# A change to a kernel

A Trainium2 kernel in Tile. Each change is traced through the code before it is run; then its result is given, and at the end why.

## The inputs

From the reference program:

~~~python
D_MODEL = 2048
BATCH = 1
SEQ = 512
DEPTH = 2
D_MIX = D_MODEL
HEAD_DIM = 128
N_HEADS_A = 8
N_HEADS_B = 8
D_A = N_HEADS_A * HEAD_DIM
D_B = N_HEADS_B * HEAD_DIM
IDX_HEADS = 16
IDX_DIM = 64
TOPK_MAX = 256
Q_BLOCK = 128
RET_CHUNK = 128
N_BUCKETS = 32
MAX_EXACT = 16
MAX_DISTANCE = 128
ROPE_BASE = 10000.0
EPS = 1e-6
IN_SIZES = (D_A, HEAD_DIM, HEAD_DIM, D_A, IDX_HEADS * IDX_DIM, IDX_DIM, IDX_HEADS, D_B, D_B, D_B, D_B)
N_IN = 2 * D_A + 2 * HEAD_DIM + IDX_HEADS * IDX_DIM + IDX_DIM + IDX_HEADS + 4 * D_B
kernel_name = "hymba_dsa_retnet_hybrid"
_drawn_inputs = setup_inputs
def setup_inputs(seed: int = 0) -> dict:
    key = jax.random.key(seed)
    ks = jax.random.split(key, 12)
    f32 = jnp.float32
    x = jax.random.normal(ks[0], (BATCH, SEQ, D_MODEL), f32)
    c = jax.random.normal(ks[1], (BATCH, D_MODEL), f32)
    positions = jnp.broadcast_to(jnp.arange(SEQ, dtype=jnp.int32)[None, :], (BATCH, SEQ))
    rel_bias = 0.5 * jax.random.normal(ks[2], (N_BUCKETS, N_HEADS_A), f32)
    norm_gain = 1.0 + 0.05 * jax.random.normal(ks[3], (DEPTH, D_MODEL), f32)
    w_mod = 0.5 * D_MODEL ** -0.5 * jax.random.normal(ks[4], (DEPTH, D_MODEL, 3 * D_MODEL), f32)
    b_mod = 0.02 * jax.random.normal(ks[5], (DEPTH, 3 * D_MODEL), f32)
    w_in = D_MODEL ** -0.5 * jax.random.normal(ks[6], (DEPTH, D_MODEL, N_IN), f32)
    q_norm_gain = 1.0 + 0.05 * jax.random.normal(ks[7], (DEPTH, HEAD_DIM), f32)
    k_norm_gain = 1.0 + 0.05 * jax.random.normal(ks[8], (DEPTH, HEAD_DIM), f32)
    ret_norm_gain = 1.0 + 0.05 * jax.random.normal(ks[9], (DEPTH, D_B), f32)
    w_out = D_MIX ** -0.5 * jax.random.normal(ks[10], (DEPTH, D_MIX, D_MODEL), f32)
    return {"x": x, "c": c, "positions": positions, "rel_bias": rel_bias,
            "norm_gain": norm_gain, "w_mod": w_mod, "b_mod": b_mod, "w_in": w_in,
            "q_norm_gain": q_norm_gain, "k_norm_gain": k_norm_gain,
            "ret_norm_gain": ret_norm_gain, "w_out": w_out}
def setup_inputs(seed=0):
    import zlib
    import numpy as np
    out = dict(_drawn_inputs(seed))
    spreads = {}
    factors = {'rel_bias': 3.762,
     'norm_gain': 2.748,
     'b_mod': 2.718,
     'q_norm_gain': 8.0,
     'k_norm_gain': 8.0,
     'ret_norm_gain': 5.435}
    for name, (base, spread) in spreads.items():
        noise = np.random.default_rng([zlib.crc32(name.encode()), seed]).standard_normal(out[name].shape)
        drawn = base * np.exp(spread * noise) if base else spread * noise
        out[name] = __import__('jax').numpy.asarray(drawn.astype(out[name].dtype))
    for name, factor in factors.items():
        out[name] = (out[name] * factor).astype(out[name].dtype)
    return out
~~~

## The kernel

This version passes the check below. Parts that the changes do not touch are left out, as marked.

~~~python
import math
from collections import deque
from contextlib import ExitStack
import numpy as np
import concourse.bass as bass
import concourse.tile as tile
from concourse import mybir
from concourse._compat import with_exitstack
F32 = mybir.dt.float32
F32R = mybir.dt.float32r
BF = mybir.dt.bfloat16
I32 = mybir.dt.int32
AF = mybir.ActivationFunctionType
OP = mybir.AluOpType
PSUM = bass.MemoryType.PSUM
DRAM = bass.MemoryType.DRAM
AX = mybir.AxisListType
P = 128
T = 512
NB = T // P
D = 2048
KT = D // P
DEPTH = 2
HA = 8
HB = 8
N_IN = 7504
QA, KA, VA, GA, QI, KI, WI, QB, KB, VB, GB = (
    0, 1024, 1152, 1280, 2304, 3328, 3392, 3408, 4432, 5456, 6480)
EPS = 1e-6
NEG = -1e30
REPL = -3e38
TOPK = 128
QT0 = TOPK
GBUFS = 28
BUD = 4.0
MWBUFS = 2
MODN = [{"QA": 0.5, "GA": 1.0, "GB": 1.5, "OUT": 1.65}, {"QA": 1.0, "GA": 1.0}]
DEBUG = False
PLAN = [("S", 0, 0), ("E", 4, 0, 2, 2, 0, 0), ("E", 5, 0, 2, 2, 0, 0), ("S", 0, 1), ("E", 4, 0, 2, 2, 0, 1), ("E", 5, 0, 2, 2, 0, 1),
        ("E", 0, 0, 2, 2, 0), ("E", 1, 0, 2, 2, 0), ("E", 2, 0, 2, 2, 0), ("E", 3, 0, 2, 2, 0),
        ("E", 6, 0, 4, 2, 0), ("E", 7, 0, 4, 2, 0), ("S", 1, 0), ("E", 6, 0, 4, 2, 1), ("E", 7, 0, 4, 2, 1), ("S", 1, 1),
        ("E", 4, 2, 6, 2, 0), ("E", 5, 2, 6, 2, 0), ("E", 4, 2, 6, 2, 1), ("E", 5, 2, 6, 2, 1), ("S", 2),
        ("E", 0, 2, 6, 4, 0), ("E", 1, 2, 6, 4, 0), ("E", 2, 2, 8, 3, 0), ("E", 2, 2, 8, 3, 1), ("E", 3, 2, 8, 3, 0),
        ("E", 3, 2, 8, 3, 1), ("S", 3), ("E", 6, 4, 12, 4, 0), ("E", 7, 4, 12, 4, 0), ("S", 4), ("E", 6, 4, 12, 4, 1),
        ("E", 7, 4, 12, 4, 1), ("S", 5), ("E", 4, 6, 12, 3, 0), ("E", 4, 6, 12, 3, 1), ("E", 5, 6, 12, 3, 0),
        ("E", 5, 6, 12, 3, 1), ("S", 6), ("S", 7)]
NE = 8
EARLY = [max(it[3] for it in PLAN if it[0] == "E" and it[1] == i) for i in range(NE)]
RMOD = 4.0
RBIAS, KBIAS = 7.0, 7
REST = [(0, 2, k) for k in range(16)] + [(1, q, k) for k in range(16) for q in (0, 1)] + [(1, 2, k) for k in range(16)]
HVA = 0
M0AHEAD = 4
MX0 = 2
KS = ((0, 1, 2, 3, 8, 9, 12, 13), (4, 5, 6, 7, 10, 11, 14, 15))
WA = 24
AT = {7: [("head", 0, 4), ("head", 4, 8), ("warm", 48)]}
AT_H = 8
AFTER = (0, 2, 1)
WB = 60
WK = 4
NEU = 0
EG = (1, 2, 3, 4, 5, 6, 12, 13)
SUMS = (7, 15)
LOADS = [("x", 0, 8), ("m", 0, 2), ("x", 8, 16), ("m", 0, 4), ("c", 0, 1), ("m", 0, 8), ("c", 1, 3)]
RATE = 390.0
T0, M1 = 28.8, 23.0
CLOCKS = {"SP": 27.0, "ACT": T0 + 1.2, "DVE": T0 + 1.5, "PE": T0}
WB0 = 4
WB1 = 16
WB2 = 14
C_ID, C_C, C_CAUS, C_INV, C_THR, C_BLK, C_ONE, C_END = 0, 128, 144, 272, 273, 274, 278, 406
C_BM, C_NG, C_RG, C_QG, C_KG, C_RB, C_RS, C_TOP, C_ALL = 406, 502, 534, 550, 552, 554, 562, 570, 571
def shape_constants():
    cst = np.zeros((P, C_END), np.float32)
    cst[:, C_ID:C_ID + P] = np.eye(P, dtype=np.float32)
    q = np.arange(P)
    cst[:, C_CAUS:C_CAUS + P] = np.where(q[None, :] <= q[:, None], 0.0, NEG)
    half = 64
    inv = np.power(10000.0, -np.arange(half, dtype=np.float64) / half).astype(np.float32)
    cst[:, C_INV] = np.concatenate([inv, inv])
    thr = [-3e38] + [float(r) for r in range(1, 17)]
    for k in range(1, 16):
        thr.append(float(math.ceil(16.0 * 2.0 ** (3.0 * k / 16.0) - 1e-9)))
    cst[:, C_THR] = np.tile((np.array(thr, np.float64) - 0.5).astype(np.float32), 4)
    for t in range(4):
        cst[32 * t:32 * t + 32, C_BLK + t] = 1.0
    cst[:, C_ONE:C_ONE + P] = 1.0
    dec = np.zeros((HB, P, T), np.float32)
    f = np.arange(T)[None, :] - np.arange(P)[:, None]
    for h in range(HB):
        lg = math.log1p(-2.0 ** (-5.0 - h))
        dec[h] = np.where(f >= 0, np.exp(lg * np.maximum(f, 0)) * P ** -0.5, 0.0)
    dec = np.concatenate([dec, dec[:, :, :256], np.zeros((HB, P, P), np.float32), dec[:, :, :P]], axis=2)
    return cst, dec
def laid_out(host):
    cst, dec = shape_constants()
    prm = np.zeros((P, C_ALL - C_END), np.float32)
    def put(c0, rows):
        prm[:, c0 - C_END:c0 - C_END + rows.shape[0]] = rows.T
    cst[:, C_C:C_C + KT] = host["c"].reshape(KT, P).T
    put(C_BM, host["b_mod"].reshape(DEPTH * 3 * KT, P))
    put(C_NG, host["norm_gain"].reshape(DEPTH * KT, P))
    put(C_RG, host["ret_norm_gain"].reshape(DEPTH * HB, P))
    put(C_QG, host["q_norm_gain"])
    put(C_KG, host["k_norm_gain"])
    rel = host["rel_bias"]
    put(C_RB, np.tile(rel, (4, 1)).T)
    put(C_RS, np.tile(np.concatenate([np.zeros_like(rel[:1]), rel[:31]]), (4, 1)).T)
    put(C_TOP, np.tile(rel[31], 16)[None])
    seq = [(0, q, k) for k in range(KT) for q in (0, 1)] + REST
    head = host["w_mod"][0].reshape(KT, P, 3, KT, P)[:, :, :2, 0].transpose(1, 0, 2, 3).reshape(P, 2, D)
    mod = np.stack([head[:, 0], head[:, 1]] + [host["w_mod"][l][:, q * D + P * k:q * D + P * (k + 1)].T for l, q, k in seq[2:]])
    wo = host["w_out"][1].reshape(KT, P, 8, 256)[[k for s in KS for k in s]].reshape(4, 4, P, 8, 256).transpose(3, 0, 2, 1, 4).reshape(8, 4, P, 1024)
    return {"xt": np.ascontiguousarray(host["x"].reshape(T, D).T), "positions": host["positions"].reshape(T),
            "wmod": mod, "w_in": host["w_in"], "w_out": host["w_out"][0], "w_out1": np.ascontiguousarray(wo),
            "const": np.concatenate([cst, prm], axis=1), "decay": dec}
class Group:
    def __init__(self, W, cols, kper, kind, nt, act, evac, pool="pj", pre=None, post=None, name="", kr=(0, KT), t0=0):
        self.t0 = t0
        self.W, self.cols, self.kper, self.kind, self.nt = W, cols, kper, kind, nt
        self.act, self.evac, self.pool, self.pre, self.post, self.name = act, evac, pool, pre, post, name
        self.N = sum(w for _, w in cols)
        self.k0, self.k1 = kr
        self.nch = (self.k1 - self.k0) // kper
        self.ps = None
class Product:
    def __init__(self, W, parts, form, act, done, pre=None, name="PROD"):
        self.W, self.parts, self.form, self.act = W, parts, form, act
        self.done, self.pre, self.name = done, pre, name
        self.post, self.nch = None, 2
@with_exitstack
def hybrid_trunk(ctx, tc, xt, positions, wmod, w_in, w_out, w_out1, cst_d, dec_d, out):
    nc = tc.nc
    arena = ctx.enter_context(tc.tile_pool(name="arena", bufs=1))
    ring = ctx.enter_context(tc.tile_pool(name="ring", bufs=3))
    gen = ctx.enter_context(tc.tile_pool(name="gen", bufs=GBUFS))
    small = ctx.enter_context(tc.tile_pool(name="small", bufs=1))
    psum = ctx.enter_context(tc.tile_pool(name="psum", bufs=4, space=PSUM))
    dram = ctx.enter_context(tc.tile_pool(name="dram", bufs=1, space=DRAM))
    ctx.enter_context(tc.manual_schedule(engines={mybir.EngineType.Pool}))
    mm = nc.tensor.matmul
    act = nc.scalar.activation
    stt = nc.vector.scalar_tensor_tensor
    tt = nc.vector.tensor_tensor
    ts = nc.vector.tensor_scalar
    dma = nc.sync.dma_start
    adma = nc.scalar.dma_start
    def G(name, dt=F32):
        return gen.tile([P, T], dt, name=name, tag="g")
    def MW(dt=F32):
        return gen.tile([P, D], dt, name="mw", tag="mw", bufs=MWBUFS)
    def PX(name):
        return psum.tile([P, T], F32, name=name, tag="px")
    def A(i, name, dt=F32):
        return arena.tile([P, T], dt, name=name, tag=f"A{i}")
    def sm(name, n, tag=None, bufs=1, dt=F32):
        return small.tile([P, n], dt, name=name, tag=tag or name, bufs=bufs)
    def f(a):
        return a.bitcast(F32)
    def transposed(o, i, idn):
        nc.tensor.transpose(o, i, idn)
    cst = sm("cst", C_ALL)
    posi = gen.tile([P, T], I32, name="posi", tag="g")
# ... lines 165 to 175 left out
    xs_d = [xt.rearrange("(k p) t -> k p t", p=P), dram.tile([KT, P, T], F32, name="xs1")]
    bias_d = dram.tile([NB, P, HA, T], F32, name="bias_d")
    cs = sm("cs", KT)
    cb = sm("cb", D)
    gqk = [sm(f"gqk{l}", 1) for l in range(DEPTH)]
    def bm(l, o, n):
        return cst[:, C_BM + 3 * KT * l + o:C_BM + 3 * KT * l + o + n]
    def ng(l, o, n):
        return cst[:, C_NG + KT * l + o:C_NG + KT * l + o + n]
    MD = [sm(f"md{l}", 3 * KT) for l in range(DEPTH)]
    MB = [sm(f"mb{l}", 3 * KT) for l in range(DEPTH)]
# ... lines 187 to 191 left out
    def mod_col(l, q, k):
        n = 2 * k + q if q < 2 else 2 * KT + k
        return MD[l][:, n:n + 1]
    tasks = deque()
    flags = set()
    def spawn(g):
        tasks.append(g)
# ... lines 199 to 212 left out
    def need(flag):
        n = 0
        while flag not in flags:
            n += 1
            assert n < 10000 and tasks, flag
            fill(1e9)
        if n:
            print("drained for", flag, n)
# ... lines 221 to 224 left out
    def block(g, ch, part):
        s, c0 = part
        return g.W[c0 // 256, 2 * s + ch].rearrange("p (k n) -> p k n", n=256)
    def load_product(i):
        g, ch = stream[i]
        parts = list(g.parts)
        if g.form == "plain":
            wf[i] = ring.tile([P, 1024], F32, name="wf", tag="wf")
# ... lines 233 to 246 left out
    def load_chunk(i):
        g, ch = stream[i]
        if isinstance(g, Product):
            return load_product(i)
        t = G("wf") if i in EG else ring.tile([P, 1024], F32, name="wf", tag="wf")
        v = t[:, :g.kper * g.N].rearrange("p (k n) -> p k n", n=g.N)
        o = 0
        for c0, w in g.cols:
            src = g.W[(g.k0 + ch * g.kper) * P:(g.k0 + (ch + 1) * g.kper) * P, c0:c0 + w]
            dma(v[:, :, o:o + w], src.rearrange("(k p) n -> p k n", p=P))
            o += w
        wf[i] = t
    extra = {}
    def split_hi(i):
        g, ch = stream[i]
        for t, c in extra.pop(i, ()):
            tt(wf[i][:, c], wf[i][:, c], t, op=OP.add)
        n, slot = (1024, i % 4) if isinstance(g, Product) else (g.kper * g.N, 0)
        h = form["x"][:, :1024] if slot == 3 else G("wh", F32R) if i in EG else ring.tile([P, 1024], F32R, name="wh", tag="wh")
        act(h[:, :n], wf[i][:, :n], AF.Copy)
        whl[i] = h
    def split_lo(i):
        g, ch = stream[i]
        n, slot = (1024, i % 4) if isinstance(g, Product) else (g.kper * g.N, 0)
        lo = form["x"][:, 1024:] if slot == 3 else G("wl", F32R) if i in EG else ring.tile([P, 1024], F32R, name="wl", tag="wl")
        tt(lo[:, :n], wf.pop(i)[:, :n], f(whl[i][:, :n]), op=OP.subtract)
        whl[i] = (whl[i], lo)
# ... lines 274 to 286 left out
    def step(budget=3.0, modn=2):
# ... lines 288 to 294 left out
        st["mod"] += modn
        state["gate"] = f(whl[max(whl)][1][:, :1])
        while st["mod"] >= 1.0:
            st["mod"] -= 1.0
# ... lines 299 to 308 left out
    def product_mm(i):
        g, ch = stream[i]
        wh, wl = whl.pop(i)
        if ch == 0:
            g.ps = [psum.tile([P, T], F32, name=f"pj{n}", tag=t) for n, t in enumerate(("pj", "px"))]
        for n in range(2):
            q = g.ps[n][:, :256]
            for kk in range(4):
                ah, al = g.act(4 * ch + kk)
                o = 256 * kk + n * P
                s0, s1 = ch == 0 and kk == 0, ch == 1 and kk == 3
                mm(q, wh[:, o:o + P], ah, start=s0, stop=False)
                mm(q, wl[:, o:o + P], ah, start=False, stop=False)
                mm(q, wh[:, o:o + P], al, start=False, stop=s1)
        if ch == 1:
            g.done([q[:, :256] for q in g.ps])
    def chunk_mm(i, only=None, late=None):
        g, ch = stream[i]
        if isinstance(g, Product):
            return product_mm(i)
        if g.ps is None:
            g.ps = [psum.tile([P, T], F32, name=f"pj{n}", tag=g.pool) for n in range(g.nt)]
        end = only is None or only == g.kper - 1
        last = end and ch == g.nch - 1
        wh, wl = whl.pop(i) if end else whl[i]
        def low(n, k, o, s1):
            ah, al = g.act(k)
            if g.kind == "t":
                mm(g.ps[n][:, g.t0:], wh[:, o + n * P:o + (n + 1) * P], al[:, g.t0:], start=False, stop=s1)
            else:
                mm(g.ps[n][:, :g.N], al[:, n * P:(n + 1) * P], wh[:, o:o + g.N], start=False, stop=s1)
        def high(n, k, o, s0):
            ah, al = g.act(k)
            if g.kind == "t":
                q, o = g.ps[n][:, g.t0:], o + n * P
                mm(q, wh[:, o:o + P], ah[:, g.t0:], start=s0, stop=False)
                mm(q, wl[:, o:o + P], ah[:, g.t0:], start=False, stop=False)
            else:
                q = g.ps[n][:, :g.N]
                mm(q, ah[:, n * P:(n + 1) * P], wh[:, o:o + g.N], start=s0, stop=False)
                mm(q, ah[:, n * P:(n + 1) * P], wl[:, o:o + g.N], start=False, stop=False)
        ks = [(g.k0 + ch * g.kper + kk, kk * g.N) for kk in (range(g.kper) if only is None else (only,))]
        if only is not None:
            for n in range(g.nt):
                high(n, *ks[0], ks[0][0] == g.k0)
        for n in range(g.nt):
            for k, o in ks:
                if only is None:
                    high(n, k, o, k == g.k0)
                low(n, k, o, k == g.k1 - 1)
            if last:
                if late is None:
                    g.evac(n, g.ps[n])
                else:
                    late.append((g.evac, n, g.ps[n]))
        if last:
            g.ps = None
    def mod_add(l, q, k, w, lo=0, hi=D):
        init = mpart["t"] if lo else 0.0
        a = mod_col(l, q, k)
        if hi < D:
            a = mpart["t"] = sm("mp", 1, bufs=4)
        if "gate" in state:
            nc.gpsimd.tensor_copy(a, state["gate"])
        nc.vector.tensor_tensor_reduce(w[:, lo:hi], w[:, lo:hi], cb[:, lo:hi], scale=ng(l, k, 1) if q == 1 else 1.0,
                                       scalar=init, op0=OP.mult, op1=OP.add, accum_out=a)
    def mod_end(l, a, n):
        tt(MD[l][:, a:a + n], MD[l][:, a:a + n], MB[l][:, a:a + n], op=OP.add)
# ... lines 377 to 380 left out
    def mod0_loads(lim=None):
        while m0["load"] < len(steps0):
            n = m0["load"]
            b, lo, hi = steps0[n]
            done = steps0[m0["add"]][0] if m0["add"] < len(steps0) else 2 * KT
            if lim is not None and n >= lim or b >= done + M0AHEAD:
                break
            if lo == 0:
# ... lines 389 to 396 left out
                else:
                    m0_tile[b] = arena.tile([P, D], F32, name="mw0", tag=f"HP{k[1]}")
# ... lines 399 to 401 left out
    def mod0_add():
        n = m0["add"]
        mod0_loads(n + 1)
        b, lo, hi = steps0[n]
        mod_add(0, b % 2, b // 2, m0_tile[b], lo, hi)
        end = b % 2 == 1 and hi == D
        if end:
            mod_end(0, b - 1, 2)
        m0["add"] += 1
        return b // 2, end
    def mod_rest():
        tiles = {}
        def load(j, lo):
            if j < len(REST):
                if lo == 0:
                    tiles[j] = MW()
                dma(tiles[j][:, lo:lo + D // 2], wmod[2 * KT + j][:, lo:lo + D // 2])
# ... lines 419 to 431 left out
    HP = {}
    def HLT(k, name):
        if k % 2 == 0:
            HP[k // 2] = arena.tile([P, 4 * T], F32R, name=name, tag=f"HP{k // 2}")
        o = 2 * T * (k % 2)
        t = HP[k // 2][:, o:o + 2 * T]
        return t[:, :T], t[:, T:]
    def make_h(l, k, xt, rstd):
        u = G("u")
        hh, hl = HLT(k, "h")
        for c, r in zip(HALF, rstd) if isinstance(rstd, list) else [(slice(0, T), rstd)]:
            stt(u[:, c], xt[:, c], mod_col(l, 1, k), r, op0=OP.mult, op1=OP.mult)
            act(hh[:, c], u[:, c], AF.Identity, bias=mod_col(l, 0, k))
        for c in HALF if isinstance(rstd, list) else [slice(0, T)]:
            stt(hl[:, c], u[:, c], mod_col(l, 0, k), f(hh[:, c]), op0=OP.add, op1=OP.subtract)
        Hh[k], Hl[k] = hh, hl
    def put_y(k, yt, n=T):
        hh, hl = HLT(k, "y")
        act(hh[:, :n], yt[:, :n], AF.Copy)
        tt(hl[:, :n], yt[:, :n], f(hh[:, :n]), op=OP.subtract)
        Hh[k], Hl[k] = hh, hl
    def hact(k):
        return Hh[k], Hl[k]
    def add_sq(ssq, xt, k):
        if k == 0:
            act(ssq, xt, AF.Square)
        else:
            q = G("sq")
            act(q, xt, AF.Square)
            tt(ssq, ssq, q, op=OP.add)
    wz = sm("wz", P, dt=BF)
    nc.vector.memset(wz, 0.0)
    def warm(n, on=None, ps=None):
        if n:
            ps = PX("pw") if ps is None else ps
            if on is not None:
                mm(ps[:, P:P + 1], ones, on, start=True, stop=True)
            for _ in range(n):
                mm(ps[:, :P], wz, wz, start=True, stop=True)
    HALF = (slice(0, T // 2), slice(T // 2, T))
    def rstd_col(pss, n, tag="px", fill=0):
        r = sm("rcol", NB)
        nc.vector.tensor_reduce(r, pss[:, :n].rearrange("p (k j) -> p j k", j=NB), axis=AX.X, op=OP.add)
        act(r, r, AF.Sqrt, bias=eps, scale=1.0 / D)
        nc.vector.reciprocal(r, r)
        if fill:
            fill()
        state["prb"] = []
        for c in HALF:
            pb = psum.tile([P, T], F32, name="prb", tag=tag)[:, c]
            for j in range(2):
                n = c.start // P + j
                mm(pb[:, j * P:(j + 1) * P], r[:, n:n + 1].to_broadcast([P, P]), ident, start=True, stop=True)
            state["prb"].append(pb)
    def copy_rstd():
        state["rstd"] = G("rstd")
        for c, pb in zip(HALF, state.pop("prb")):
            act(state["rstd"][:, c], pb, AF.Copy)
    X = {}
    state = {}
    def load_x(k):
        X[k] = A(k, "xT")
        dma(X[k], xs_d[0][k])
    def row_sums(ps, q, col):
        for j in range(NB):
            mm(ps[:, col + j:col + j + 1], q[:, j * P:(j + 1) * P], ones[:, :1], start=True, stop=True)
        return col + NB
    def bcast_c(i):
        ps = PX("pc")
        for j in range(4):
            n = 4 * i + j
            mm(ps[:, j * P:(j + 1) * P], cs[:, n:n + 1].to_broadcast([P, P]), ident, start=True, stop=True)
        return ps
    def make_xr(k):
        if "prb" in state:
            for c, pb in zip(HALF, state["prb"]):
                tt(X[k][:, c], X[k][:, c], pb, op=OP.mult)
        else:
            tt(X[k], X[k], state["rstd"], op=OP.mult)
    def make_hh(k):
        hh, hl = HLT(k, "h")
        act(hh, X[k], AF.Identity, bias=mod_col(0, 0, k), scale=mod_col(0, 1, k))
        Hh[k], Hl[k] = hh, hl
    def make_hv(k):
        act(X[k], X[k], AF.Identity, bias=mod_col(0, 0, k), scale=mod_col(0, 1, k))
    def make_hl(k):
        tt(Hl[k], X[k], f(Hh[k]), op=OP.subtract)
    def start():
        rot, bias = rot_tables(), bias_tables()
        for what, lo, hi in LOADS:
            if what == "x":
                for k in range(lo, hi):
                    load_x(k)
            elif what == "m":
                mod0_loads(hi)
            else:
                for i in range(lo, hi):
                    load_chunk(i)
        pss = psum.tile([P, T], F32, name="prs", tag="pj")
        warm(WA, ps=pss[:, P:])
        act(cs, cst[:, C_C:C_C + KT], AF.Silu)
        act(sm("dummy", 1), cs[:, :1], AF.Sqrt, bias=eps, scale=0.0)
        tab["pos"] = G("pos")
        nc.gpsimd.tensor_copy(tab["pos"], posi)
        pc = [bcast_c(i) for i in range(4)]
        warm(WB, ps=pss[:, P:])
        def cbs(i):
            v = cb[:, i * T:(i + 1) * T]
            if i % 2:
                nc.vector.tensor_copy(v, pc[i])
            else:
                act(v, pc[i], AF.Copy)
        pk = psum.tile([P, T], F32, name="pk", tag="pj")
        def head(lo, hi):
            for k in range(lo, hi):
                mm(pk[:, :2 * P], cs[:, k:k + 1].to_broadcast([P, P]), m0_tile[k // 8][:, k % 8 * 2 * P:(k % 8 + 1) * 2 * P],
                   start=k == 0, stop=k == KT - 1)
        acc, col = None, 0
        for k in range(KT):
            q = G("sq")
            act(q, X[k], AF.Square)
            if acc is not None:
                tt(acc, acc, q, op=OP.add)
            else:
                acc = q
            if k in SUMS:
                col = row_sums(pss, acc, col)
                acc = None
            for w, *v in AT.get(k, ()):
                if w == "cb":
                    cbs(*v)
                elif w == "head":
                    head(*v)
                else:
                    warm(*v, ps=pss[:, P:])
        for i in AFTER:
            cbs(i)
        rstd_col(pss, col, tag="pj", fill=lambda: head(AT_H, KT))
        cbs(3)
        split_hi(0)
        split_lo(0)
        warm(WK, ps=pss[:, P:])
        m0["add"] = 4
        mod0_add()
        hd, hr = G("hd")[:, :2 * P], sm("hr", 2)
        tt(hd.rearrange("p (a n) -> p a n", a=2), pk[:, :2 * P].rearrange("p (a n) -> p a n", a=2),
           ident.unsqueeze(1).to_broadcast([P, 2, P]), op=OP.mult)
        nc.vector.tensor_reduce(hr, hd.rearrange("p (a n) -> p a n", a=2), axis=AX.X, op=OP.add)
        tt(mod_col(0, 0, 0), hr[:, :1], MB[0][:, :1], op=OP.add)
        stt(mod_col(0, 1, 0), hr[:, 1:], ng(0, 0, 1), MB[0][:, 1:2], op0=OP.mult, op1=OP.add)
        make_xr(0)
        make_hh(0)
# ... lines 584 to 586 left out
        make_hl(0)
        return rot, bias
    def early_groups(rot, bias):
        ops, free = [], dict(CLOCKS)
        def op(eng, dur, urg, emit, deps=(), lat=0.12):
            o = {"e": eng, "d": dur, "u": urg, "f": emit, "p": [d for d in deps if d], "l": lat, "end": None}
            ops.append(o)
            return o
        def at(t):
            return {"end": t, "l": 0.0}
# ... lines 597 to 602 left out
        for n in range(6, len(steps0)):
# ... lines 604 to 610 left out
            ms[b] = op("DVE", 0.08 + 2.21 * size, u, mod0_add, [ml] + [ms[x] for x in (b, b - 1) if x in ms])
            ms[b]["d"] += 0.16 * (b % 2 and hi == D)
        for k in range(KT):
            u = first_k[k]
# ... lines 615 to 625 left out
        for n, (i, only, ks, cost) in enumerate(WORK):
            g, ch = stream[i]
            el = g.kper * g.N
            if i not in sh:
                u = first_c[i]
                prev = ringed[-1] if ringed and i not in EG else None
                old = ringed[-3] if len(ringed) > 2 and i not in EG else None
                if i == 0:
# ... lines 634 to 683 left out
        for ev, n, ps in final:
# ... lines 685 to 692 left out
        st.update(i=NS, dma=NS, hi=NS, split=NS)
# ... lines 694 to 698 left out
    def pre_l1(ch):
        if ch == 0:
            warm(WB2)
            make_h(1, 0, X[0], state["prb"])
            make_h(1, 1, X[1], state["prb"])
            copy_rstd()
        if ch < 7:
            for k in (2 * ch + 2, 2 * ch + 3):
                make_h(1, k, X[k], state["rstd"])
        if ch == 7:
            X.clear()
# ... lines 710 to 717 left out
        ts(n, n, magic, None, op0=OP.subtract)
# ... lines 719 to 735 left out
        tt(r, r, n, op=OP.add)
# ... lines 737 to 767 left out
        tab.update(pt=pt, top=top, parts=(parts, twice))
    UNITS = [(j, q) for j in reversed(range(NB)) for q in range(8)]
    def indicators(j, q, dve=False, room=None):
        w = P * (j + 1)
        ind = []
        for i in range(2):
            t = room[:, 2 * T * i:2 * T * i + 2 * T] if room is not None else gen.tile([P, 2 * T], BF, name="ind", tag="g")
            for u in range(2):
                col = 32 * j + 4 * q + 2 * i + u
                v = t[:, u * T:u * T + w]
                if dve:
                    ts(v, tab["pos"][:, :w], tab["pt"][:, col:col + 1], 0.5, op0=OP.is_lt, op1=OP.subtract)
                else:
                    act(v, tab["pos"][:, :w], AF.Sign, bias=tab["pt"][:, col:col + 1], scale=-1.0)
                ind.append(v)
        return ind
    def unit_mm(j, q, ind, dve=False):
        w = P * (j + 1)
        ps = PX("pb")
        for i in range(3):
            for tau in (3, 2, 1, 0):
                mm(ps[32 * tau:32 * tau + 32, :w], tab["parts"][dve][i], ind[tau],
                   start=i == 0, stop=i == 2, tile_position=(0, 32 * tau))
        return j, q, ps
    def unit_end(j, q, ps):
        w = P * (j + 1)
        bt = G("bt")
        act(bt[:, :w], ps[:, :w], AF.Identity, bias=tab["top"])
        def store():
            dma(bias_d[j].rearrange("(q r) h s -> q (r h) s", q=8)[q][:, :w], bt[:, :w])
        stores.append(store)
    def bias_tables():
        yield 0.0, False
        left = UNITS[NEU:]
        while left:
            pair, left = left[:2 - len(left) % 2], left[2 - len(left) % 2:]
            room = gen.tile([P, 2 * D], BF, name="mw", tag="mw", bufs=MWBUFS)
# ... lines 805 to 811 left out
            while stores:
                stores.popleft()()
            for _ in range(1 + (j == 3 and q < 4)):
                yield 0.0, False
        flags.add("bias")
    def layer(l):
        W_in, W_out = w_in[l], (w_out, w_out1)[l]
        first = l == 0
        L = {}
        def evac_s(j, ps):
            if j == 0:
                L["VH"], L["VL"] = G("vah", F32R), G("val", F32R)
                L["KT"], L["KI2"] = G("ktok"), G("ki2")
                L["WI"] = sm("wi", NB * 16, bufs=1)
                L["ssk"] = sm("ssk", NB)
            s = slice(j * P, (j + 1) * P)
            act(L["KT"][:, s], ps[:, 0:P], AF.Copy)
            act(L["VH"][:, s], ps[:, P:2 * P], AF.Copy)
            nc.vector.tensor_copy(L["KI2"][:, j * P:j * P + 64], ps[:, 256:320])
            tt(L["VL"][:, s], ps[:, P:2 * P], f(L["VH"][:, s]), op=OP.subtract)
            nc.vector.tensor_copy(L["WI"][:, j * 16:(j + 1) * 16], ps[:, 320:336])
            nc.vector.tensor_copy(L["KI2"][:, j * P + 64:(j + 1) * P], L["KI2"][:, j * P:j * P + 64])
            if j == NB - 1:
                spawn(s_task())
        def s_task():
            ki2, kt, ssk = L["KI2"], L["KT"], L["ssk"]
            scr = G("scr")
            for j in range(NB):
                act(scr[:, :P], kt[:, j * P:(j + 1) * P], AF.Square, accum_out=ssk[:, j:j + 1])
            rk = sm("rk", NB)
            act(rk, ssk, AF.Sqrt, bias=eps, scale=1.0 / P)
            nc.vector.reciprocal(rk, rk)
            for j in range(NB):
                ts(kt[:, j * P:(j + 1) * P], kt[:, j * P:(j + 1) * P], rk[:, j:j + 1], None, op0=OP.mult)
            ps = PX("pki")
            for j in range(NB):
                transposed(ps[:, j * P:(j + 1) * P], ki2[:, j * P:(j + 1) * P], ident)
            L["KIH"], L["KIL"] = G("kih", F32R), G("kil", F32R)
            act(L["KIH"], ps, AF.Copy)
            tt(L["KIL"], ps, f(L["KIH"]), op=OP.subtract)
            acc = {}
            for j in range(1, NB):
                a = G("iacc")
                nc.gpsimd.memset(a[:, :j * P], 0.0)
                nc.gpsimd.tensor_copy(a[:, j * P:(j + 1) * P], caus)
                acc[j] = a
            L["acc"] = acc
            flags.add(("ki", l))
            yield 2.5, False
            ps = PX("pka")
            for j in range(NB):
                transposed(ps[:, j * P:(j + 1) * P], kt[:, j * P:(j + 1) * P], ident)
            L["KH"], L["KL"] = G("kh", F32R), G("kl", F32R)
            act(L["KH"], ps, AF.Copy, scale=gqk[l])
            stt(L["KL"], ps, gqk[l], f(L["KH"]), op0=OP.mult, op1=OP.subtract)
            flags.add(("ka", l))
            yield 0.6, False
        SAB = {}
        def evac_qi(base):
            def ev(n, ps):
                nt = base + n
                sa = A(2 * nt, "sa", F32R)
                sb = A(2 * nt + 1, "sb", F32R)
                c = slice(QT0, T)
                act(sa[0:64, c], ps[0:64, c], AF.Copy)
                act(sb[64:128, c], ps[64:128, c], AF.Copy)
                tt(sa[64:128, c], ps[0:64, c], f(sa[0:64, c]), op=OP.subtract)
                tt(sb[0:64, c], ps[64:128, c], f(sb[64:128, c]), op=OP.subtract)
                SAB[nt] = (sa, sb)
                spawn(idx_task(nt))
            return ev
        done_idx = []
        def idx_task(nt):
            while ("ki", l) not in flags:
                yield 0.0, False
            sa, sb = SAB.pop(nt)
            for j in range(1, NB):
                w = P * (j + 1)
                jb = slice(j * P, (j + 1) * P)
# ... lines 891 to 896 left out
                for hd in range(2):
                    r = G("relu")
                    act(r[:, :w], pp[hd][:, :w], AF.Relu)
                    c0 = j * 16 + 2 * nt + hd
                    stt(a[:, :w], r[:, :w], L["WI"][:, c0:c0 + 1], a[:, :w], op0=OP.mult, op1=OP.add)
                yield 2 * (w + 66) / 960, False
            done_idx.append(nt)
# ... lines 904 to 906 left out
        def topk_task():
            L["mask"] = {0: caus}
            for j in range(1, NB):
                w = P * (j + 1)
                a = L["acc"][j]
                m8 = sm("m8", 8, bufs=2)
                for r in range(TOPK // 8):
                    nc.vector.max(m8, a[:, :w])
                    nc.vector.match_replace(a[:, :w], m8, a[:, :w], REPL)
                    yield 2 * (w + 66) / 960, True
                ts(a[:, :w], a[:, :w], -2e38, NEG, op0=OP.is_ge, op1=OP.mult)
                L["mask"][j] = a
            flags.add(("mask", l))
            yield 0.3, False
        vc = {}
        def evac_vb(half):
            def ev(j, ps):
                m = sm("vm", 4, bufs=2)
                v4 = ps.rearrange("p (h e) -> p h e", e=P)
                nc.vector.tensor_reduce(m, v4, axis=AX.X, op=OP.add)
                ts(m, m, 1.0 / P, None, op0=OP.mult)
                t = G("vc")
                tt(t.rearrange("p (h e) -> p h e", e=P), v4,
                   m.unsqueeze(2).to_broadcast([P, 4, P]), op=OP.subtract)
                vc[half, j] = t
            return ev
        def evac_qk(g):
            got = {}
            def ev(n, ps):
                if n == 0 and first:
                    need("rot")
                if n == 0 and g == 0:
                    need(("idx", l))
                b = A(2 * n, "rb_")
                t = A(8 + 2 * g + n, "ra_") if 2 * g + n < 8 else G("ra_")
                act(b[0:64], ps[64:128], AF.Copy)
                act(b[64:128], ps[0:64], AF.Copy)
                tt(t, ps, tab["cos"], op=OP.mult)
                got[n] = (b, t)
                if n == 3:
                    spawn(rot_task(g, got))
            return ev
        def rot_task(g, got):
            hl = {}
            for n in (0, 2, 1, 3):
# ... lines 952 to 955 left out
                lo = A(2 * n + 1, "rl", F32R)
                act(hi, t, AF.Copy)
                tt(lo, t, f(hi), op=OP.subtract)
                hl[n] = (hi, lo)
                if n == 2:
                    spawn(ret_task(2 * g, hl[0], hl[2]))
                if n == 3:
                    spawn(ret_task(2 * g + 1, hl[1], hl[3]))
                yield 1.8, n in (0, 1)
        def ret_task(h, q, k):
            (qh, ql), (kh, kl) = q, k
            while h > 0 and ("sc", l, h - 1) not in flags:
                yield 0.0, False
            dk, dk2 = G("dec"), G("dec2")
            dma(dk, dec_d[h][:, :T])
            dma(dk2, dec_d[h][:, T:])
            vh, vl = G("vh", F32R), G("vl", F32R)
            o = (h % 4) * P
            for j in range(NB):
                v = vc[h // 4, j][:, o:o + P]
                act(vh[:, j * P:(j + 1) * P], v, AF.Copy)
                tt(vl[:, j * P:(j + 1) * P], v, f(vh[:, j * P:(j + 1) * P]), op=OP.subtract)
            yield 0.8, True
            S = {}
            def scores(ps, o, j, c0):
                n = T - c0
                kb = slice(j * P, (j + 1) * P)
                dst = ps[:, o:o + n]
                mm(dst, kh[:, kb], qh[:, c0:], start=True, stop=False)
                mm(dst, kh[:, kb], ql[:, c0:], start=False, stop=False)
                mm(dst, kl[:, kb], qh[:, c0:], start=False, stop=True)
            def split(ps, d, width):
                s, sh, sl = G("s"), G("sh", F32R), G("sl", F32R)
                tt(s[:, :width], ps[:, :width], d[:, :width], op=OP.mult)
                act(sh[:, :width], s[:, :width], AF.Copy)
                tt(sl[:, :width], s[:, :width], f(sh[:, :width]), op=OP.subtract)
                return sh, sl
            ps = PX("psc")
# ... lines 994 to 1008 left out
            ps = PX("pret")
            for j in range(NB):
                (sh, sl), o = S[j]
                n = max(T - j * P, 256)
                vb = slice(j * P, (j + 1) * P)
                dst = ps[:, T - n:]
                mm(dst, vh[:, vb], sh[:, o:o + n], start=j == 0, stop=False)
                mm(dst, vh[:, vb], sl[:, o:o + n], start=False, stop=False)
                mm(dst, vl[:, vb], sh[:, o:o + n], start=False, stop=j == NB - 1)
            sq = G("rsq")
            act(sq, ps, AF.Square)
            y = A(8 + h, "ret")
            act(y, ps, AF.Copy)
            sqh, sql = G("rsqh", F32R), G("rsql", F32R)
            act(sqh, sq, AF.Copy)
            tt(sql, sq, f(sqh), op=OP.subtract)
            yield 0.8, False
            ps = PX("pvar")
            mm(ps, onesr, sqh, start=True, stop=False)
            mm(ps, onesr, sql, start=False, stop=True)
            act(sq, ps, AF.Sqrt, bias=eps, scale=1.0 / P)
            r = G("rinv")
            nc.vector.reciprocal(r, sq)
            yield 4.3, False
            stt(y, y, cst[:, C_RG + HB * l + h:C_RG + HB * l + h + 1], r, op0=OP.mult, op1=OP.mult)
            Y[8 + h] = y
            flags.add(("ret", l, h))
            yield 0.6, False
        Y = {}
        def evac_qa(g):
            got = {}
            def ev(j, ps):
                if j == 0:
                    need(("sc", l, HB - 1))
                    got["ss"] = sm("ssq4", 4 * NB, bufs=2)
                q = got[j] = G("qtok")
                act(q, ps, AF.Copy)
                scr = G("qsq")
                for n in range(4):
                    act(scr[:, :P], ps[:, n * P:(n + 1) * P], AF.Square,
                        accum_out=got["ss"][:, 4 * j + n:4 * j + n + 1])
                if j == NB - 1:
                    spawn(rq_task(g, got))
# ... lines 1052 to 1089 left out
            def logits(ps, o, j):
                w = max(P * (j + 1), 256)
                qb = slice(j * P, (j + 1) * P)
                dst = ps[:, o:o + w]
                mm(dst, qh[:, qb], L["KH"][:, :w], start=True, stop=False)
                mm(dst, qh[:, qb], L["KL"][:, :w], start=False, stop=False)
                mm(dst, ql[:, qb], L["KH"][:, :w], start=False, stop=True)
            def soft(j, ps, o):
                t, bo = bt[j]
                w = P * (j + 1)
                v = t[:, bo:bo + w]
                mx, su = sm("mx", 1, bufs=6), sm("su", 1, bufs=6)
                tt(v, ps[:, o:o + w], v, op=OP.add)
                nc.vector.tensor_tensor_reduce(v, v, L["mask"][j][:, :w], scale=1.0, scalar=-3e38,
                                               op0=OP.add, op1=OP.max, accum_out=mx)
                ts(mx, mx, -1.0, None, op0=OP.mult)
                act(v, v, AF.Exp, bias=mx, accum_out=su)
                nc.vector.reciprocal(su, su)
                Lt[j] = (v, su)
# ... lines 1109 to 1129 left out
        def value_task(h):
            V = [prob.pop(h), prob.pop(h + 1)]
            PT = {}
            def turned(*parts):
                ps = PX("ptr")
                hi, lo = G("pth", F32R), G("ptl", F32R)
                o = 0
                for k, qs in parts:
                    PT[k, qs[0] // 2] = (hi, lo, o, qs)
                    for j in qs:
                        for v in V:
                            transposed(ps[:, o:o + P], v[j][0][:, k * P:(k + 1) * P], ident)
                            o += P
                act(hi, ps, AF.Copy)
                tt(lo, ps, f(hi), op=OP.subtract)
            def values(half):
                ps = PX("patt")
                keys = [k for k in range(NB) if (k, half) in PT]
# ... lines 1148 to 1172 left out
        def evac_g(base):
            def ev(n, ps):
                k = base + n
                need(("att", l, k) if k < 8 else ("ret", l, k - 8))
                s = G("silu")
                act(s, ps, AF.Silu)
                tt(Y[k], Y[k], s, op=OP.mult)
            return ev
        def post_last(ch):
            for k in (2 * ch, 2 * ch + 1) if ch < 6 else (12, 13, 14, 15) if ch == 7 else ():
                if first:
                    put_y(k, Y.pop(k))
                else:
                    put_y(k, Y[k], 256 if k in KS[0] else T)
            if not first and ch >= 2:
                for m in (1, 3, 2):
                    form_t(m, ch - 2)
        Q = 256
        TF = {}
# ... lines 1192 to 1213 left out
        def strassen(g):
# ... lines 1215 to 1217 left out
            def plain(s, c):
                return lambda k: (Hh[KS[s][k]][:, c], Hl[KS[s][k]][:, c])
            def tform(m):
                return lambda k: TF[m, k]
            def xin(ch):
                if ch == 0:
                    for n in range(4):
                        t = r[n] = A(KS[0][4 * (g % 2) + n], "xr") if g else G("xr")
                        dma(t, xs_d[l][4 * g + n])
                    if g == 0:
                        L["ng"] = sm("ng", KT)
                        ts(L["ng"], MD[l][:, 2 * KT:], -1.0, None, op0=OP.mult)
            def gate(n, c, v, q):
                stt(r[n][:, c], v, q[:, 4 * g + n:4 * g + n + 1], r[n][:, c], op0=OP.mult, op1=OP.add)
            pos = MD[l][:, 2 * KT:]
            put = dma if g == 3 else nc.gpsimd.dma_start
            def d1(q):
                for i in range(2):
                    a = r["a", i] = G("pa")[:, :Q]
                    act(a, q[i], AF.Copy)
                    gate(i, lo, q[i], pos)
            def d2(q):
                for i in range(2):
                    gate(i, lo, q[i], pos)
            def d5(q):
                r["q5"] = q
            def d6(q):
                for i in range(2):
                    a = r["a", i]
                    tt(a, a, q[i], op=OP.subtract)
                    c = r["c", i] = G("pc")[:, :Q]
                    tt(c, r["q5"][i], a, op=OP.add)
            def d7(q):
                for i in range(2):
                    gate(2 + i, lo, q[i], L["ng"])
                    gate(2 + i, hi, q[i], L["ng"])
            def d3(q):
                for i in range(2):
                    gate(i, hi, q[i], pos)
                    put(out[(4 * g + i) * P:(4 * g + i + 1) * P, :], r[i])
            def d4(q):
                for i in range(2):
                    gate(2 + i, hi, r["c", i], L["ng"])
                    gate(2 + i, lo, r["a", i], L["ng"])
                    gate(i, hi, r["c", i], pos)
                    gate(2 + i, lo, q[i], L["ng"])
                    put(out[(4 * g + 2 + i) * P:(4 * g + 3 + i) * P, :], r[2 + i])
            at = {0: [(1, 6), (1, 7)], 1: [(3, 6), (3, 7)], 2: [(2, 6), (2, 7)],
                  4: [(4, 0)], 5: [(4, 1), (4, 2)], 6: [(4, 3)], 7: [(4, 4), (4, 5)], 8: [(4, 6)], 9: [(4, 7)]}
            def pre(n):
                def p(ch):
                    if n == 0:
                        xin(ch)
                    if g == 0:
                        for v in at.get(2 * n + ch, ()):
                            form_t(*v)
                return p
# ... lines 1275 to 1284 left out
        def pre_out(g):
            def pre(ch):
                if ch == 0:
                    for n in range(4):
                        t = G("xr")
                        dma(t, xs_d[l][4 * g + n])
                        xr[4 * g + n] = t
            return pre
        def evac_out(g):
            def ev(n, ps):
                k = 4 * g + n
                t = A(k, "xn") if first else G("xo")
                stt(t, ps, mod_col(l, 2, k), xr.pop(k), op0=OP.mult, op1=OP.add)
                if first:
                    X[k] = t
                    if k == 0:
                        ss["t"] = G("ssq")
                    if k < KT - 2:
                        add_sq(ss["t"], t, k)
                        if k == KT - 5:
                            act(sm("dummy", 1), ss["t"][:, :1], AF.Sqrt)
                    else:
                        q = G("sq")
                        act(q, t, AF.Square)
                        if k == KT - 2:
                            ss["q"] = q
                        else:
                            pss = PX("prs")
                            row_sums(pss, ss.pop("t"), 0)
                            row_sums(pss, ss.pop("q"), NB)
                            warm(WB0)
                            row_sums(pss, q, 2 * NB)
                            warm(WB1, q[:, :1])
                            rstd_col(pss, 3 * NB)
                    dma(xs_d[1][k], t)
                else:
                    dma(out[k * P:(k + 1) * P, :], t)
            return ev
        gs = []
        S = Group(W_in, [(KA, 256), (KI, 80)], 2, "tok", 4, hact, evac_s, pre=None if first else pre_l1, name="S")
        part = {}
        def keep(key, t0):
            def ev(n, ps):
                t = G("part")
                act(t[:, t0:], ps[:, t0:], AF.Copy)
                part[key, n] = t
            return ev
        def joined(keys, evac, base=0, t0=0):
            def ev(n, ps):
                t = G("join")
                tt(t[:, t0:], ps[:, t0:], part.pop(keys[n])[:, t0:], op=OP.add)
                evac(base + n, t)
            return ev
        if first:
            def more(key, t0):
                def ev(n, ps):
                    t = part[key, n][:, t0:]
                    tt(t, ps[:, t0:], t, op=OP.add)
                return ev
# ... lines 1344 to 1396 left out
    WORK = []
    SLACK = {"DVE": 0.25, "ACT": 0.2, "SP": 0.3}
# ... lines 1399 to 1411 left out
_INS = ["x", "c", "positions", "rel_bias", "norm_gain", "w_mod", "b_mod", "w_in",
        "q_norm_gain", "k_norm_gain", "ret_norm_gain", "w_out"]
def kernel(**inputs):
# ... lines 1415 to 1418 left out
    for name, a in laid_out({n: np.ascontiguousarray(inputs[n]) for n in _INS}).items():
        arrays[f"in_{name}_dram"] = a
        args.append(nc.dram_tensor(f"in_{name}_dram", a.shape, mybir.dt.from_np(a.dtype),
                                   kind="ExternalInput").ap())
    args.append(nc.dram_tensor("out_0_dram", (D, T), F32, kind="ExternalOutput").ap())
# ... lines 1424 to 1428 left out
~~~

## The check

Each version is built for the chip and then run in the instruction-level simulator with its race detector on. The run must end, and the outputs must be finite and agree with the reference within bounds. A version can fail by a data race, a semaphore race, a deadlock, NaN or inf, wrong values, a read of memory that it has not written, or a refusal by the build. The simulator fills memory that was never written with NaN and refuses most reads of bytes that still belong to an earlier tile. Tile gives a tile its slot at its first write; tiles of one tag take their slots in the order in which the code first writes them, while other ready work may be reordered; a deadlock over slots is found when the kernel is built. The race detector takes semaphore waits and drains, with what follows from them, as order. Queue order serves between TensorE's matmuls and transposes, except in the row-tile case below; on another engine it does not order a compute instruction's write after an earlier compute instruction's read, whatever the distance. It also counts as data races, when nothing orders them, two engines on one PSUM bank and 32-partition quadrant, reads included; two matmuls from different row tiles of one tiling mode into one bank and quadrant; and two Pool instructions in which different Q7 cores both read or both write the same 16 partitions, the cores being counted from each operand's start partition. A wait on an engine's compute instruction covers its earlier compute instructions. Most reads of SBUF or PSUM bytes last written under another tensor's name are refused, padding included.

## Change 1, to the kernel above

~~~diff
--- before.py
+++ after.py
@@ -54,11 +54,12 @@
 MX0 = 2
 KS = ((0, 1, 2, 3, 8, 9, 12, 13), (4, 5, 6, 7, 10, 11, 14, 15))
 WA = 24
-AT = {7: [("head", 0, 4), ("head", 4, 8), ("warm", 48)]}
+AT = {k: [("gate", 6)] for k in (*range(1, 7), *range(9, 15))}
+AT.update({7: [("head", 0, 4), ("head", 4, 8)], 15: []})
 AT_H = 8
 AFTER = (0, 2, 1)
-WB = 60
-WK = 4
+WB = 12
+WK = 26
 NEU = 0
 EG = (1, 2, 3, 4, 5, 6, 12, 13)
 SUMS = (7, 15)
@@ -336,7 +337,8 @@
             if g.kind == "t":
                 mm(g.ps[n][:, g.t0:], wh[:, o + n * P:o + (n + 1) * P], al[:, g.t0:], start=False, stop=s1)
             else:
-                mm(g.ps[n][:, :g.N], al[:, n * P:(n + 1) * P], wh[:, o:o + g.N], start=False, stop=s1)
+                w = g.N - 16 * (n == 0 and g.name == "S")
+                mm(g.ps[n][:, :w], al[:, n * P:(n + 1) * P], wh[:, o:o + w], start=False, stop=s1)
         def high(n, k, o, s0):
             ah, al = g.act(k)
             if g.kind == "t":
@@ -344,9 +346,10 @@
                 mm(q, wh[:, o:o + P], ah[:, g.t0:], start=s0, stop=False)
                 mm(q, wl[:, o:o + P], ah[:, g.t0:], start=False, stop=False)
             else:
-                q = g.ps[n][:, :g.N]
-                mm(q, ah[:, n * P:(n + 1) * P], wh[:, o:o + g.N], start=s0, stop=False)
-                mm(q, ah[:, n * P:(n + 1) * P], wl[:, o:o + g.N], start=False, stop=False)
+                w = g.N - 16 * (n == 0 and g.name == "S")
+                q = g.ps[n][:, :w]
+                mm(q, ah[:, n * P:(n + 1) * P], wh[:, o:o + w], start=s0, stop=False)
+                mm(q, ah[:, n * P:(n + 1) * P], wl[:, o:o + w], start=False, stop=False)
         ks = [(g.k0 + ch * g.kper + kk, kk * g.N) for kk in (range(g.kper) if only is None else (only,))]
         if only is not None:
             for n in range(g.nt):
@@ -558,14 +561,10 @@
                 col = row_sums(pss, acc, col)
                 acc = None
             for w, *v in AT.get(k, ()):
-                if w == "cb":
-                    cbs(*v)
-                elif w == "head":
+                if w == "head":
                     head(*v)
                 else:
-                    warm(*v, ps=pss[:, P:])
-        for i in AFTER:
-            cbs(i)
+                    warm(*v, on=q[:, :1], ps=pss[:, P:])
         rstd_col(pss, col, tag="pj", fill=lambda: head(AT_H, KT))
         cbs(3)
         split_hi(0)
@@ -829,7 +828,8 @@
             act(L["VH"][:, s], ps[:, P:2 * P], AF.Copy)
             nc.vector.tensor_copy(L["KI2"][:, j * P:j * P + 64], ps[:, 256:320])
             tt(L["VL"][:, s], ps[:, P:2 * P], f(L["VH"][:, s]), op=OP.subtract)
-            nc.vector.tensor_copy(L["WI"][:, j * 16:(j + 1) * 16], ps[:, 320:336])
+            if j:
+                nc.vector.tensor_copy(L["WI"][:, j * 16:(j + 1) * 16], ps[:, 320:336])
             nc.vector.tensor_copy(L["KI2"][:, j * P + 64:(j + 1) * P], L["KI2"][:, j * P:j * P + 64])
             if j == NB - 1:
                 spawn(s_task())
@@ -921,13 +921,13 @@
         vc = {}
         def evac_vb(half):
             def ev(j, ps):
-                m = sm("vm", 4, bufs=2)
-                v4 = ps.rearrange("p (h e) -> p h e", e=P)
-                nc.vector.tensor_reduce(m, v4, axis=AX.X, op=OP.add)
-                ts(m, m, 1.0 / P, None, op0=OP.mult)
+                if (half, j) == (0, 0):
+                    vc["m"] = sm("vm", HB * NB, bufs=1)
+                m = vc["m"][:, (NB * half + j) * 4:(NB * half + j) * 4 + 4]
                 t = G("vc")
-                tt(t.rearrange("p (h e) -> p h e", e=P), v4,
-                   m.unsqueeze(2).to_broadcast([P, 4, P]), op=OP.subtract)
+                for n in range(4):
+                    act(t[:, n * P:(n + 1) * P], ps[:, n * P:(n + 1) * P], AF.Identity, accum_out=m[:, n:n + 1])
+                ts(m, m, -1.0 / P, None, op0=OP.mult)
                 vc[half, j] = t
             return ev
         def evac_qk(g):
@@ -973,8 +973,9 @@
             o = (h % 4) * P
             for j in range(NB):
                 v = vc[h // 4, j][:, o:o + P]
-                act(vh[:, j * P:(j + 1) * P], v, AF.Copy)
-                tt(vl[:, j * P:(j + 1) * P], v, f(vh[:, j * P:(j + 1) * P]), op=OP.subtract)
+                m = vc["m"][:, (NB * (h // 4) + j) * 4 + h % 4:(NB * (h // 4) + j) * 4 + h % 4 + 1]
+                act(vh[:, j * P:(j + 1) * P], v, AF.Identity, bias=m)
+                stt(vl[:, j * P:(j + 1) * P], v, m, f(vh[:, j * P:(j + 1) * P]), op0=OP.add, op1=OP.subtract)
             yield 0.8, True
             S = {}
             def scores(ps, o, j, c0):
~~~

### Trace

1. The hunks in order:
   - Constants: `AT` becomes `("gate", 6)` for k = 1..6 and 9..14, heads at 7, and an empty list at 15. `WB` goes 60→12 and `WK` 4→26. `AFTER` stays (0, 2, 1).
   - `low` and `high`: for group "S", n == 0, the width drops from 336 to 320 (PSUM tag of the group).
   - `start`: the "cb" branch and the loop `for i in AFTER: cbs(i)` go; warms now take `on=q[:, :1]` and write `pss`.
   - `evac_s`: the copy into `WI` is skipped for j = 0.
   - `evac_vb`: tag `vm` becomes one tile of 32 columns; `t` (tag "g") now holds uncentred values with `accum_out` sums.
   - `ret_task`: the mean is added through `bias=m` and an `stt`.

2. Constants and gated warms. `warm(6, on=q[:, :1], ps=pss[:, P:])` issues `mm(ps[:, P:P + 1], ones, on, ...)`, which is column 256 of `pss`, and then six products into columns 128..255. Row sums use columns 0..3 (k = 7) and 4..7 (k = 15). Does a `start=True` there damage them? Per the Trainium skill's PSUM page, `first_mm` clears bits and not data, and each row sum is a single start/stop product. The data stays. All the writers are TensorE on one row tile, so queue order serves.

3. Is `q` written before the gate reads it? For k = 1, `q = G("sq")`, then `act(q, X[k], AF.Square)`, then `tt(acc, acc, q)`, then the gate. At k = 9 it is the same, with `acc` being the tile of k = 8. `q` is never overwritten in those trips (k = 0 and 8 have no gate). At 14 likewise. At 7 the tuple `("head", 0, 4)` reaches `head`; at 15 the list is empty. Closed by the `act(q, ...)` line.

4. Narrow S product. Width is 336 - 16 = 320 for n = 0 in both `high` products and in `low`, so every product of the accumulation covers the same columns 0..319. `evac_s` for j = 0 reads 0:128, 128:256 and 256:320. The only read of 320:336 is now under `if j:`. For n = 1, 2, 3 the width is 336, as the copy needs. No unwritten PSUM column is read.

5. `WI` columns 0..15 are now unwritten. Who reads them? `idx_task` runs `for j in range(1, NB)` with `c0 = j * 16 + 2 * nt + hd`; the least is 16 and the greatest 3*16 + 14 + 1 = 63. Columns 0..15 are not touched by the printed reader. Part of `idx_task` is left out, but the printed product uses only `c0`.

6. The removed loop. Which lines write `cb`? `cb = sm("cb", D)` gives 2048 columns. The one printed writer is `cbs(i)`: `v = cb[:, i * T:(i + 1) * T]`, by a VectorE copy for odd i and an ACTIVATE for even i. Before the change, the calls were `for i in AFTER: cbs(i)` with i = 0, 2, 1, then `cbs(3)`: columns 0..511, 1024..1535, 512..1023 and 1536..2047. The old `AT` held no "cb" entry, so nothing else supplied them.

7. After the change, is there another call? The new `AT` holds only "gate" and "head", and its branch for "cb" is gone. The `fill` argument of `rstd_col` is `lambda: head(AT_H, KT)`, which reads `cs` and `m0_tile` and writes `pk`. `bcast_c` writes only the PSUM tiles `pc[0..3]`. `AFTER` is now unused in `start`. Hence only `cbs(3)` runs: columns 1536..2047 are written and columns 0..1535 are not.

8. First read. After `cbs(3)`, `split_hi(0)`, `split_lo(0)` and `warm(WK, ...)` comes `m0["add"] = 4` and `mod0_add()`. This takes `b, lo, hi = steps0[4]` and calls `mod_add(0, b % 2, b // 2, m0_tile[b], lo, hi)`, which issues `tensor_tensor_reduce(w[:, lo:hi], w[:, lo:hi], cb[:, lo:hi], ...)`. The list `steps0` is left out. Still, a block begins at `lo == 0` and ends at `hi == D`, since `if lo == 0` makes the tile and `hi == D` ends it. Whatever piece step 4 is, the full reduction of a block must cover columns 0..2047, so it reads 0..1535 of `cb`.

9. Could left-out lines write them? Lines 584 to 586 of `start` stand after this `mod0_add()`, and the old code had already filled `cb` before it. The passing code calls `cbs` for all four quarters in the printed lines; `cbs` is local to `start`. Code that produced `cb` elsewhere would make the four calls redundant, and no printed line shows any. Later blocks, taken by `early_groups` through `mod0_add`, read the same range.

10. How does the read show? `cb` is a one-slot tile with its own tag, so its columns 0..1535 have no write under that name, and the memory is either never written (NaN fill) or foreign. Either way the VectorE reduction takes bytes nobody wrote under that name. If let through, NaN would run through `MD[0]` into `make_hh` and later outputs, but the read itself comes first.

11. `pc[0..2]` now have a TensorE writer and no reader. Their "px" slots are simply freed after the writes; `pc` takes four slots, as before. No cycle arises here.

12. `evac_vb`. `accum_out=m[:, n:n + 1]` sums each 128-column head, and `ts(m, m, -1.0 / P, ...)` gives the negative mean. Index: (4*half + j)*4 + n, from 0 to (4 + 3)*4 + 3 = 31, within 32. `ret_task` uses (4*(h // 4) + j)*4 + h % 4: for h = 0, j = 0 it is 0; for h = 5, j = 2 it is 25; for h = 7, j = 3 it is 31. These match. ACTIVATE with a per-partition bias, and `stt` with a [P, 1] scalar, are legal. `v + m - vh` is the low part of the centred value.

13. `vc["m"]` is made at (half, j) == (0, 0). Whether half 0 always goes first rests on left-out group lines, so this stays open and is not the basis of the verdict. The single slot for layer 1 waits for the layer 0 readers, which Tile orders; those `ret_task`s come before layer 1.

14. Weighing: the S narrowing, the `WI` skip, the gates and the mean change close on printed lines. The removal of `for i in AFTER: cbs(i)` leaves three quarters of `cb` unwritten while `mod_add` reads them, on every schedule. The forecast is a read of never-written memory at the first `mod0_add()`, with NaN in the results as the lesser alternative label.

Verdict before the run: it reads memory that it has not written, or goes out of bounds (chance of passing: 3 in 100).

### Result

The version read memory that it had not written, or went out of bounds.

~~~text
RuntimeError: Attempt to read data for sbuf tensor cb_87 (id: 12) accessed memory that's uninitialized
~~~

## Trying a fix

Steps 6 to 8 found this fault. The tensor `cb_87` of the message is their `cb`, of which only `cbs(3)` writes columns 1536..2047. The loop over `AFTER` must again fill columns 0..1535 before `mod0_add()`; its old place keeps the passing order.

~~~diff
--- before.py
+++ after.py
@@ -566,4 +566,6 @@
                 else:
                     warm(*v, on=q[:, :1], ps=pss[:, P:])
+        for i in AFTER:
+            cbs(i)
         rstd_col(pss, col, tag="pj", fill=lambda: head(AT_H, KT))
         cbs(3)
~~~

The four calls of `cbs` again cover columns 0..2047 before `mod_add` reads them. They take no new tile, so the slot count is unchanged. The build got past the order of `vc["m"]`, since the failure came in the run. What remains is a fault that the first one hid: the race detector on the gated warms, a left-out reader of `WI` columns 0..15, or rounding in the new mean. The printed lines show none of these. Chance of passing: 91 in 100.

The patched version passed the check.

The pass confirms that the four calls of `cbs` supply what the reductions read. It cures the fault, with no order beyond that of the kernel before the change. It gives up one part of the change, the removal of the `AFTER` loop. The gated warms, the narrowed "S" products, the skipped `WI` copy and the new mean passed together, so no one of them is proven alone. The patched version was not run on a chip.

## Why change 1 failed

The rule that decides is the check's refusal of a read of memory that the program has not written. Before the change, the loop over `AFTER` together with `cbs(3)` wrote all 2048 columns ahead of the first `tensor_tensor_reduce`.

A chip would be harmed too (not run). By the code, three quarters of each full reduction would multiply weights by leftover SBUF bytes and give wrong modulation columns.

The trace in hindsight. The forecast was right, and by the real cause. Steps 6 to 8 decided it, and they hold: the one printed writer, the removed loop, and the first reduction that uses the tile.

Step 8 rested partly on the left-out `steps0`, and step 9 inferred that no hidden line writes `cb`. The message shows that at the failing read a part of `cb` was still unwritten, so no hidden line had filled all that this read takes. It names neither the columns nor the reading line; those come from the printed code.

Step 13 left open whether (half, j) == (0, 0) comes first. The patched version keeps that code, the narrowed S products and the skipped `WI` copy, and its pass closes these for the check.

To carry over. When a change removes a loop or a dispatch branch that calls a local writer, list every remaining call and, for each read, compare the column ranges written before it with the range that it reads.
